# A change to a kernel

A Trainium2 kernel in raw Bass for eight cores. Each change is traced through the code before it is run; then its result is given, and at the end why.

## The inputs

From the reference program:

~~~python
D_MODEL = 1024
BATCH = 1
SEQ = 512
DEPTH = 1
N_META = 16
N_HEADS = 16
N_KV_HEADS = 4
HEAD_DIM = 64
Q_GROUP = N_HEADS // N_KV_HEADS
WINDOW = 128
BLOCK = 128
SSM_WIDTH = D_MODEL // 2
SSM_GROUP_CH = 16
SSM_GROUPS = SSM_WIDTH // SSM_GROUP_CH
SSM_STATE = 64
N_DIR = 2
DT_MIN = 1e-3
DT_MAX = 1e-1
D_FF = 2816
EPS = 1e-6
NEG = -1e30
ATTN_Q = N_HEADS * HEAD_DIM
ATTN_KV = N_KV_HEADS * HEAD_DIM
SPLITS = [ATTN_Q, ATTN_Q + ATTN_KV, ATTN_Q + 2 * ATTN_KV,
          ATTN_Q + 2 * ATTN_KV + SSM_WIDTH,
          ATTN_Q + 2 * ATTN_KV + SSM_WIDTH + D_MODEL]
IN_COLS = ATTN_Q + 2 * ATTN_KV + SSM_WIDTH + 2 * D_MODEL
kernel_name = "hybrid_s5_swa_macaron_encoder"
~~~

## The kernel

This version passes the check below. Parts that the changes do not touch are left out, as marked.

~~~python
import math
from contextlib import ExitStack
import numpy as np
import concourse.bass as bass
from concourse import mybir
F32 = mybir.dt.float32
F32R = mybir.dt.float32r
ALU = mybir.AluOpType
ACT = mybir.ActivationFunctionType
AX = mybir.AxisListType
CORES = 8
P = 128
D = 1024
KD = D // P
SEQ, META = 512, 16
T = META + SEQ
OWN = SEQ // CORES
# ... lines 18 to 26 left out
HEADS, KVH, DH, QG = 16, 4, 64, 4
WINDOW = 128
AHEAD = OWN + WINDOW
BLOCKS = (T - WINDOW - AHEAD) // OWN + 1
KEYS = AHEAD + BLOCKS * META + WINDOW
KTILES = KEYS // P
FAR = 3e32
GROUPS, STATE, CH = 32, 64, 16
SSM = GROUPS * CH
KS = SSM // P
GB = P // CH
CHUNK = 8
NCH = T // CHUNK
OCH = OWN // CHUNK
# ... lines 41 to 51 left out
TILES = HEADS // 2
PW, UB, UA = 0, 18, 36
# ... lines 54 to 60 stand in the diff
    return half * (FH + KD) + FH + m
C_U = 2 * (FH + KD)
C_K = C_U + 2
C_V = C_K + 1
C_Q = C_V + 1
# ... lines 66 to 77 left out
B_DOWN2 = B_UP2 + UP2
ACC_BANK = [2, 3, 2, 3, 2, 3, 3, 1, 2, 3, 0, 1, 2] + [0, 1, 2, 3] * 2 + [0, 2, 1] + [0, 3]
# ... lines 80 to 86 stand in the diff
def up_block(p):
    return B_UP2 + (4 * (p // 2) + p % 2 + 2, 9, 10)[max(0, p - 3)]
SSM_AT, SSM_STAGES = 6, 7
MADE = [*range(1, KS), 0]
# ... lines 91 to 103 left out
    slot, before, last = [], [], {}
# ... lines 105 to 109 left out
        before.append(last.get(n, OPENED[n] if n in (S_HI, S_HI + 1, S_X) else None))
# ... lines 111 to 119 left out
class Chain:
    def __init__(self, eng, sem):
        self.eng, self.sem, self.n = eng, sem, 0
    def __call__(self, ins):
        self.n += 1
        ins.then_inc(self.sem, 1)
        self.eng.wait_ge(self.sem, self.n)
def after(eng, sem, n):
    if n > 0:
        eng.wait_ge(sem, n)
def build(nc, tokens, key_distance, ssm_mask, ffn1_norm, ffn1_w_gate, ffn1_w_up, ffn1_w_down, mix_norm, w_in,
# ... lines 131 to 133 left out
    with ExitStack() as ctx:
        def sb(name, shape, dt=F32, stack=ctx):
            return stack.enter_context(nc.sbuf_tensor(name, shape, dt))
        def sem(name):
            return ctx.enter_context(nc.semaphore(name))
# ... lines 139 to 144 left out
        def over_x(*shape):
            nonlocal at
            n = int(np.prod(shape))
            part = x_area[:, at:at + n]
            at += n
            dims = "abcd"[:len(shape)]
            return part.rearrange(f"p ({' '.join(dims)}) -> p {' '.join(dims)}", **dict(zip(dims, shape)))
        ev = over_x(2, 512)
        qT = over_x(2, QG, OWN)
        gsig = over_x(2 * KD, OWN)
        dist_area = over_x(T)
# ... lines 156 to 166 stand in the diff
        with ExitStack() as s0:
            wh = sb("wh", [P, 2, CW], F32R, s0)
        wh_slot = sb("wh_slot", [P, 2, CW])
        ident = sb("ident", [P, P])
# ... lines 171 to 174 left out
        own_group = sb("own_group", [P, GB, CH])
# ... lines 176 to 178 left out
        expo = sb("expo", [P, 1])
        first_copy = sb("first_copy", [P, 1])
# ... lines 181 to 186 stand in the diff
        sums = sb("sums", [P, 2 * GB * PCH])
        ssum, sq = sums[:, 0:T], sums[:, T:2 * T]
        y1 = sums[:, 640:640 + KS * OWN]
# ... lines 190 to 192 left out
        raw_row = diag[:].rearrange("p t n -> p (t n)")
        c_raw = raw_row[:, 0:2 * P].rearrange("p (q n) -> p q n", q=2)
        b_raw = raw_row[:, 2 * P:4 * P].rearrange("p (q g c) -> p q g c", q=2, g=GB)
        PS = ctx.enter_context(nc.psum_tensor("PS", [P, 8, 512], F32))
        made = ExitStack()
        w1 = sb("w1", [P, 2, GB, P], stack=made)
        kern = sb("kern", [P, 2, GB, CHUNK, CH], stack=made)
        with ExitStack() as s1:
# ... lines 201 to 220 stand in the diff
        power_tmp = [kern_row[:, (4 + q) * P:(5 + q) * P] for q in (0, 1)]
        with ExitStack() as s2:
            w1b = [w1[:]]
            W = kern[:].rearrange("p q g s c -> p (q g s c)").rearrange("p (n g t k) -> p n g t k", n=4, g=GB, t=CHUNK)
            scan_tmp = sb("scan_tmp", [P, 4, GB, NCH], stack=s2)
            ta, tb = scan_tmp[:, 0:2], scan_tmp[:, 2:4]
# ... lines 227 to 238 stand in the diff
            negm = sb("negm", [P, TILES], stack=s2)
# ... lines 240 to 248 stand in the diff
            sb("to_kern", [P, 2 * GB * P], stack=s2)
            xk = [sb(f"xk_{n}", [P, KD, P], F32R, s2) for n in ("hi", "lo")]
        with ExitStack() as s2:
            more_in = sb("more_in", [P, 2, CW], stack=s2)
            arg = sb("arg", [P, KS * OWN], stack=s2)
# ... lines 254 to 262 left out
            rstd_o = sb("rstd_o", [P, 1], stack=s2)
# ... lines 264 to 275 stand in the diff
        consts_made, lam_dt, lam_tr = sem("consts_made"), sem("lam_dt"), sem("lam_tr")
        act_small, act_small_done, powers_ready = sem("act_small"), sem("act_small_done"), sem("powers_ready")
        dve_chain, pool_chain = sem("dve_chain"), sem("pool_chain")
        w_loaded = [sem(f"w_loaded{slot}") for slot in range(N_SLOTS)]
        w_hi, w_lo, chunk_done = sem("w_hi"), sem("w_lo"), sem("chunk_done")
        half_loaded = sem("half_loaded")
        x_tr, x_copied = sem("x_tr"), sem("x_copied")
        norms = [{k: sem(f"{k}_{n}") for k in ("sq_ready", "xh_ready", "sum_ready", "xl_ready", "ssq_mm", "var_ready",
                                               "rcol_ready", "diag_ready", "bcast_mm", "rstd_ready")} for n in (0, 1)]
# ... lines 285 to 302 stand in the diff
                             "pv_mm", "yas_ready", "dist_in"))
        glu_sig, ysf_ready, mg_ready = (sem(n) for n in ("glu_sig", "ysf_ready", "mg_ready"))
        own = [{k: sem(f"own_{k}_{n}") for k in ("sq_ready", "ssq_mm", "var_ready", "rstd_ready", "xn_ready")}
               for n in (2, 3)]
        silu2, gg2 = sem("silu2"), sem("gg2")
        down2_half, bcast_o_mm, stored = sem("down2_half"), sem("bcast_o_mm"), sem("stored")
        block = ctx.enter_context(nc.Block())
        F, B = slice(0, STATE), slice(STATE, P)
# ... lines 311 to 331 left out
        def of_keys(row):
            blocks = row[..., AHEAD:KEYS - WINDOW].rearrange("p (b n) -> p b n", n=META)
            return row[..., 0:AHEAD], blocks, row[..., KEYS - WINDOW:KEYS]
        def words(c):
            return FH * P if c < C_U and c % (FH + KD) >= FH else CW
# ... lines 337 to 343 stand in the diff
                return ring[:, n]
# ... lines 345 to 364 left out
        def _(sp):
            def weight_chunk(c, parts, first_half=None):
                if BEFORE[c] is not None:
                    sp.wait_ge(chunk_done, BEFORE[c] + 1)
                elif S_ADDED <= SLOT[c] < S_HI:
                    all_kept(sp)
                elif S_MORE <= SLOT[c] < S_SCAN:
                    sp.wait_ge(sin_mm, 2 * KS)
                elif S_SCAN <= SLOT[c] < S_KEYS:
                    sp.wait_ge(y_mm, KS)
# ... lines 375 to 380 left out
                for dst, src in parts:
                    sp.dma_start(dst, src).then_inc(w_loaded[SLOT[c]], LOAD // len(parts))
                if c == DIST_AFTER:
                    for b in (0, 1):
                        for dst, src in zip(of_keys(dist[b * OWN:(b + 1) * OWN, :]), key_pieces(key_distance)):
                            sp.dma_start(dst, src).then_inc(dist_in, 16)
# ... lines 387 to 446 left out
        def _(pool):
            step = Chain(pool, pool_chain)
            def tt(o, x0, x1, op):
                step(pool.tensor_tensor(o, x0, x1, op))
# ... lines 451 to 572 left out
            for i in range(KS):
# ... lines 574 to 578 left out
                pool.dma_start(phase_dram[MADE[i]], sums[:]).then_inc(phase_kept, 16)
# ... lines 580 to 591 stand in the diff
                step(pool.tensor_copy(decay[:, par],
                                      prm[:, R8, i * GB:(i + 1) * GB].unsqueeze(2).to_broadcast([P, GB, NCH])))
                pool.memset(decay[:, par, :, 0:1], 0.0).then_inc(decay_ready, 1)
            def input_kernel_in(i):
                after(pool, sin_mm, 2 * i - 2)
                pool.dma_start(w1b[i % 2].rearrange("p q g n -> p (q g n)"), w1_dram[i]).then_inc(w1_in[i % 2], 16)
# ... lines 598 to 606 stand in the diff
                    pool.tensor_copy(c_pair[:, n, :, 0::2, :],
                                     cT[:, MADE.index(i), n].rearrange("p (j q c) -> p j q c", j=GB // 2, q=2))
                pool.tensor_scalar(c_pair[:, 2, :, 0::2, :],
                                   cT[:, MADE.index(i), 1].rearrange("p (j q c) -> p j q c", j=GB // 2, q=2),
                                   -1.0, None, ALU.mult).then_inc(c_paired, 1)
            token_rstd(1)
            pool.wait_ge(chunk_done, C_U)
# ... lines 614 to 640 stand in the diff
                pool.tensor_tensor(rstd_o[:], var_o[:], expo[:], ALU.pow).then_inc(s["rstd_ready"], 1)
        @block.tensor
        def _(pe):
# ... lines 644 to 709 left out
            def ssm_kernels(c):
                banks = ssm_banks(c)
# ... lines 712 to 724 left out
            def ssm_lags(c, h):
                banks = ssm_banks(c)
# ... lines 727 to 824 left out
            for j in (0, 1):
                c = C_U + j
                chunk_ready(c)
                for t in (0, 1):
# ... lines 829 to 832 left out
                    stand(2 * bt, c, t, KD, xh, xl, norms[1]["xl_ready"] if bt == 0 else None, every=2
                          ).then_inc(chunk_done if t else u_mm, 1)
# ... lines 835 to 840 left out
            for a in (0, 1):
                pe.wait_ge(u_ready, a + 1)
                stand(2 * a, C_K, a, KD, xh, xl, every=2).then_inc(chunk_done if a else k_mm, 1)
# ... lines 844 to 859 left out
            def own_chunk(n, k):
# ... lines 861 to 866 left out
                wide(ACC_BANK[b:b + 2], c, lambda j: xo[:, j, :], k).then_inc(chunk_done, 1)
            def ssm_input(i):
                par = i % 2
                after(pe, w1_in[par], 16 * ((i + 1) // 2))
                pe.wait_ge(u_in[i // 2], 16 * CHUNK)
                after(pe, sin_ev, 6 * i)
                for ri, bank in ((0, 6), (1, 0)):
                    for g in range(GB):
                        for part in (F, B):
                            ins = pe.matmul(PS[part, bank + g // 4, (g % 4) * NCH:(g % 4 + 1) * NCH],
# ... lines 877 to 894 stand in the diff
                        for j in range(GB // 2):
# ... lines 896 to 911 stand in the diff
                if t == 0:
                    pe.wait_ge(sin_ev, 6 * KS)
                after(pe, biased, t - 3)
                q = qT[part, a, 2 * rp:2 * rp + 2, :].rearrange("p r n -> p (r n)")
                for dst, keys in zip(of_keys(PS[:, score_bank(t), 0:KEYS]), key_pieces(kT[part, a])):
                    ins = pe.matmul(dst, q, keys, start=True, stop=True)
                ins.then_inc(s_mm, 1)
            def turn_probs(t):
                pe.wait_ge(p_ready, t + 1)
                after(pe, pt_act, t)
                for j in range(KTILES):
                    ins = pe.transpose(PS[:, 7, tile(j)], sc[:, t % 3, tile(j)], ident[:])
                ins.then_inc(t_mm, 1)
# ... lines 925 to 931 stand in the diff
                    for r in (0, 1):
                        own = slice(r * OWN, (r + 1) * OWN)
                        ins = pe.matmul(PS[own, 4, t * OWN:(t + 1) * OWN], vt[:, j, dims], pt[:, t % 2, j, own],
                                        start=j == 0, stop=j == KTILES - 1)
                ins.then_inc(pv_mm, 1)
            pe.wait_ge(u_ready, KS)
# ... lines 938 to 947 left out
            ins.then_inc(chunk_done, 1)
# ... lines 949 to 966 left out
            own_chunk(2, 0)
# ... lines 968 to 978 stand in the diff
                    values(t - 1)
# ... lines 980 to 983 left out
                if t == TILES - 2:
                    pe.wait_ge(z_ready, 1)
                    pe.wait_ge(gates_ev, 4)
                    chunk_ready(C_GLU)
                    stream(ACC_BANK[B_GLU], C_GLU, lambda j: z[:, j * OWN:(j + 1) * OWN], KS, True, True
                           ).then_inc(chunk_done, 1)
# ... lines 990 to 993 left out
            pe.wait_ge(biased, TILES)
            for k in range(4):
                chunk_ready(C_BA + k)
                wide(ACC_BANK[B_BA:B_BA + 2], C_BA + k, lambda j: yas[:, j, :], k).then_inc(chunk_done, 1)
            pe.wait_ge(ysf_ready, 1)
            for n in (0, 1):
                b = B_BS + n
                chunk_ready(C_BS + n)
                stream(ACC_BANK[b], C_BS + n, lambda j: ysf[:, j, :], KS, True, True).then_inc(chunk_done, 1)
                turn(B_BA + n)
            turn(B_BS)
            for k in range(4):
                pe.wait_ge(mg_ready, k // 2 + 1)
                chunk_ready(C_OUT + k)
                wide(ACC_BANK[B_OUT:B_OUT + 2], C_OUT + k, lambda j: mg[:, j // 4, 0, j % 4, :], k).then_inc(chunk_done, 1)
# ... lines 1009 to 1012 left out
            def up_sum_squares():
                pe.wait_ge(own[0]["sq_ready"], 1)
                for a in (0, 1):
                    ins = pe.matmul(PS[a * OWN:(a + 1) * OWN, 5, 0:1], ssq_o[:], ones[:, 0:1], start=True, stop=True)
                ins.then_inc(own[0]["ssq_mm"], 1)
# ... lines 1018 to 1023 left out
            for n in range(6):
                b = B_UP2 + (2 * n if n < 4 else 4 + n)
                banks = ACC_BANK[b:b + 2] if n < 4 else (ACC_BANK[b], ACC_BANK[B_UP2 + UP2 - 1])
                for k in range(4):
# ... lines 1028 to 1031 left out
                    if n == 0 and k % 2 == 0:
                        pe.wait_ge(own[0]["xn_ready"], k // 2 + 1)
# ... lines 1034 to 1067 left out
            for h, part in enumerate(HALVES):
                pe.wait_ge(own[1]["sq_ready"], h + 1)
                for k in range(part.start, part.stop):
                    ins = pe.matmul(PS[0:OWN, 5, 0:1], sqo[:, k, :], ones[:, 0:1], start=k == 0, stop=k == KD - 1)
            ins.then_inc(own[1]["ssq_mm"], 1)
            pe.wait_ge(own[1]["rstd_ready"], 1)
# ... lines 1074 to 1076 left out
        def _(act):
            def tn(k):
                return prm[:, k]
            def split_hi(c):
                after(act, chunk_done, c - 1)
                act.wait_ge(w_loaded[SLOT[c]], LOAD * FILLS[c])
                act.activation(hi(c)[:, 0:words(c)], raw(c)[:, 0:words(c)], ACT.Copy).then_inc(w_hi, 1)
            def evacuate(b):
                if b == B_DOWN2:
                    act.wait_ge(down2_half, 1)
                else:
                    act.wait_ge(chunk_done, BLOCK_END[b] + 1)
                after(act, tr_mm, b - 1)
                dst, src = ev[:, b % 2], PS[:, ACC_BANK[b], :]
                if b < B_GATE:
                    dst = dst.rearrange("p (r b d) -> p r b d", b=2, r=QG)
                    src = src.rearrange("p (b r d) -> p r b d", b=2, r=QG)
                act.activation(dst, src, ACT.Copy).then_inc(ev_ready, 1)
# ... lines 1095 to 1102 left out
            def rstd_out(n):
                act.wait_ge(norms[n]["bcast_mm"], 1)
                act.activation(rstd_b[:, 0:FULL * P], PS[:, 6, :], ACT.Copy)
                act.activation(rstd_b[:, FULL * P:T], PS[:, 7, 0:REST], ACT.Copy).then_inc(norms[n]["rstd_ready"], 1)
            def ssm_kernels(c, stages):
                banks = ssm_banks(c)
                for i, stage in ssm_slots(c):
# ... lines 1110 to 1115 left out
                    if stage == 4:
                        act.wait_ge(w1t_mm, i + 1)
                        after(act, w1_kept, 16 * i)
                        for ri in (0, 1):
                            act.activation(w1[:, ri].rearrange("p (a g) n -> p a (g n)", a=2),
                                           PS[:, banks[2 * ri]:banks[2 * ri] + 2, :], ACT.Copy).then_inc(w1_ev, 1)
                    if stage == 6:
# ... lines 1123 to 1131 stand in the diff
                    for n, g in enumerate((mix_norm[0], ffn2_norm[0], final_norm)):
                        act.dma_start(gains[:, n + 1, :], g.rearrange("(k p) -> p k", p=P)).then_inc(const_loaded, 16)
# ... lines 1134 to 1140 left out
            def up_step(f):
# ... lines 1142 to 1144 left out
                if f == 0:
                    act.wait_ge(lam_tr, 1)
                    act.activation(prm[:, LR:LI + 1].rearrange("p q g -> p (q g)"), PS[:, 5, 0:2 * GROUPS], ACT.Copy)
                    act.activation(tn(DT), PS[:, 5, 2 * GROUPS:3 * GROUPS], ACT.Exp).then_inc(act_small_done, 1)
# ... lines 1149 to 1156 left out
                if f == FH:
                    act.wait_ge(chunk_done, c_down(0, KD - 1) + 1)
                act.activation(gh[:, f % FH, :], t2[:, b], ACT.Copy).then_inc(gh_ready, 1)
# ... lines 1160 to 1174 left out
            for k in range(KD):
# ... lines 1176 to 1178 left out
                if k == 3:
                    act.wait_ge(half_loaded, 16)
                    act.activation(hi(0)[:, 0:KD * P], raw(0)[:, 0:KD * P], ACT.Copy).then_inc(w_hi, 1)
                if k == 6:
                    act.wait_ge(w_loaded[SLOT[0]], LOAD)
                    act.activation(hi(0)[:, KD * P:CW], raw(0)[:, KD * P:CW], ACT.Copy).then_inc(w_hi, 1)
# ... lines 1185 to 1197 left out
            def regroup_out(i):
                act.wait_ge(u_ready, i + 1)
                act.dma_start(u_dram[i].rearrange("g c s k -> (g c) (s k)"),
                              uT[:, i].rearrange("p s k -> p (s k)")).then_inc(u_out[i // 2], 16)
            def regroup_in(later):
                gs = slice(later * 2 * GB, (later + 1) * 2 * GB)
                act.wait_ge(u_out[later], 32)
                for s in range(CHUNK):
                    act.dma_start(U[s * CH:(s + 1) * CH, gs, :],
                                  u_dram.rearrange("b g c s k -> s c (b g) k")[s][:, gs, :]).then_inc(u_in[later], 16)
# ... lines 1208 to 1218 left out
            def state_inputs(i):
                after(act, sx_ready, i - 1)
                for ri, bank in ((0, 6), (1, 0)):
                    act.wait_ge(sin_mm, 2 * i + ri + 1)
                    def src(part):
                        return PS[part, bank:bank + 2, 0:4 * NCH].rearrange("p a (g k) -> p a g k", g=4)
                    def dst(part, cols):
                        return sin_[part, i % 2, ri, :, cols].rearrange("p (a g) k -> p a g k", a=2)
                    act.activation(dst(F, slice(0, NCH - OCH)), src(F)[:, :, :, OCH:NCH], ACT.Copy).then_inc(sin_ev, 1)
                    act.activation(dst(F, slice(NCH - OCH, NCH)), src(F)[:, :, :, 0:OCH], ACT.Copy).then_inc(sin_ev, 1)
                    act.activation(dst(B, slice(None, None, -1)), src(B), ACT.Copy).then_inc(sin_ev, 1)
            def queries(a):
                act.wait_ge(tr_mm, a + 1)
                act.activation(qT[:, a].rearrange("p r n -> p (r n)"), PS[:, 4, TR_COL[a]:TR_COL[a] + QG * OWN], ACT.Copy,
                               scale=DH ** -0.5).then_inc(q_ready, 1)
            def gates_out(n):
# ... lines 1235 to 1249 stand in the diff
                act.activation(row, row, ACT.Exp, bias=negm[:, t:t + 1], accum_out=rs[:, t:t + 1])
                act.activation(sk[:, t:t + 1], sk[:, t:t + 1], ACT.Exp).then_inc(exp_done, 1)
            def values_out():
                act.wait_ge(rk_mm, 1)
                act.wait_ge(chunk_done, C_V + 1)
                act.activation(rcol[:, FULL + 1:FULL + 3], PS[:, 5, 256:258], ACT.Copy).then_inc(rk_ready, 1)
# ... lines 1256 to 1267 left out
            queries(1)
# ... lines 1269 to 1279 stand in the diff
                if t == 2:
# ... lines 1281 to 1286 left out
                act.activation(pt[:, t % 2].rearrange("p j n -> p (j n)"), PS[:, 7, 0:KEYS], ACT.Copy).then_inc(pt_act, 1)
                if t == 1:
                    act.wait_ge(gelu_arg, 1)
                    act.activation(arg[:], arg[:], ACT.Exp, scale=-GELU_SCALE).then_inc(gelu_exp, 1)
# ... lines 1291 to 1293 left out
            act.activation(yas[:], PS[:, 4, :].rearrange("p (m n) -> p m n", m=KD), ACT.Copy).then_inc(yas_ready, 1)
            act.wait_ge(tr_mm, B_GLU + 1)
            act.activation(sig[:].rearrange("p b n -> p (b n)"), PS[:, 5, KS * OWN:2 * KS * OWN], ACT.Sigmoid).then_inc(glu_sig, 1)
# ... lines 1297 to 1307 left out
        def _(ve):
            link = Chain(ve, dve_chain)
            def as_f32(ap):
                return ap.bitcast(F32)
            def tt(o, x0, x1, op):
                link(ve.tensor_tensor(o, x0, x1, op))
# ... lines 1314 to 1328 left out
            def norm_step(n, k):
# ... lines 1330 to 1332 left out
                if n == 1:
                    ve.wait_ge(s["sum_ready"], k + 1)
                    ve.tensor_tensor(ssum, ssum, sq, ALU.add).then_inc(s["sum_ready"], 1)
# ... lines 1336 to 1339 left out
            def token_var(n):
# ... lines 1341 to 1343 left out
                ve.tensor_scalar(var[0:REST, FULL:FULL + 1], PS[0:REST, 4, FULL:FULL + 1], 1.0 / D, EPS,
                                 ALU.mult, ALU.add).then_inc(s["var_ready"], 1)
# ... lines 1346 to 1355 left out
            def ssm_setup():
# ... lines 1357 to 1359 left out
                link(ve.reciprocal(prm[:, DEN], prm[:, DEN]))
# ... lines 1361 to 1371 stand in the diff
                gs = slice(MADE[i] * GB, (MADE[i] + 1) * GB)
                ve.wait_ge(ssm_in, i * 128 + 128)
                after(ve, lag_mm, i)
                coef = [prm[:, k, gs].unsqueeze(2).to_broadcast([P, GB, CH]) for k in (CR, CI)]
                cmul([bb[:, 0], bb[:, 1]], coef, [b_raw[:, 0], b_raw[:, 1]],
                     [tmp[:, q, 0:P].rearrange("p (g c) -> p g c", g=GB) for q in (0, 1)])
                link(ve.tensor_scalar(bb[:, 2], bb[:, 1], -1.0, None, ALU.mult))
                for odd in (0, 1):
                    for ri in (0, 1):
                        ins = ve.tensor_copy(bb_pair[:, ri, odd::2, odd, :], bb[:, 2 * ri, odd::2, :])
# ... lines 1382 to 1393 stand in the diff
                gs = slice(MADE[i] * GB, (MADE[i] + 1) * GB)
                after(ve, phase_kept, 16 * i)
# ... lines 1396 to 1500 left out
            for half in (0, 1):
                for f in range(half * FH, (half + 1) * FH):
                    up_step(f)
                if half == 1:
                    ve.wait_ge(phase_kept, 16 * KS)
# ... lines 1506 to 1515 left out
            def u_tile(bt):
# ... lines 1517 to 1521 left out
                ins.then_inc(u_ready, 1)
            ve.wait_ge(u_mm, 1)
            u_tile(0)
            ve.wait_ge(chunk_done, C_U + 1)
# ... lines 1526 to 1536 left out
            ve.wait_ge(chunk_done, C_U + 2)
# ... lines 1538 to 1542 left out
            for a in (0, 1):
                if a:
                    ve.wait_ge(chunk_done, C_K + 1)
# ... lines 1546 to 1549 left out
            def scan(i):
                par = i % 2
# ... lines 1552 to 1557 stand in the diff
                for q, t in ((0, ta), (1, tb)):
                    link(ve.tensor_tensor_scan(states[:, q].rearrange("p g k -> p (g k)"),
                                               decay[:, par].rearrange("p g k -> p (g k)"),
                                               t[:, 0].rearrange("p g k -> p (g k)"), 0.0, ALU.mult, ALU.add))
# ... lines 1562 to 1570 left out
                ins.then_inc(sx_ready, 1)
                ve.wait_ge(sx_ready, i + 1)
                if i == 0:
                    ve.wait_ge(chunk_done, C_V + 1)
                after(ve, y_mm, i)
                power = [cpw[:, q, i * GB:(i + 1) * GB].unsqueeze(3).to_broadcast([P, GB, CHUNK, OCH]) for q in (0, 1)]
                state = [sx[:, par, r].unsqueeze(2).to_broadcast([P, GB, CHUNK, OCH]) for r in (0, 1)]
                for n, (q, r) in enumerate(((0, 0), (1, 1), (0, 1), (1, 0))):
                    ins = ve.tensor_tensor(W[:, n], power[q], state[r], ALU.mult)
# ... lines 1580 to 1591 stand in the diff
                ve.wait_ge(s_mm, t + 1)
                after(ve, t_mm, t - 2)
                link(ve.scalar_tensor_tensor(out=sc[:, t % 3], in0=dist, scalar=negslope[:, t:t + 1],
                                             in1=PS[:, score_bank(t), 0:KEYS], op0=ALU.mult, op1=ALU.add))
                ve.sem_inc(biased, 1)
# ... lines 1597 to 1610 left out
            for t in range(TILES):
                normalised(t)
# ... lines 1613 to 1621 stand in the diff
                    ve.tensor_scalar(arg[:], arg[:], -EXP_RANGE / GELU_SCALE, None, ALU.max).then_inc(gelu_arg, 1)
                if t == 2:
                    ve.wait_ge(gelu_exp, 1)
                    ts(arg[:], arg[:], 1.0, ALU.add)
                    link(ve.reciprocal(arg[:], arg[:]))
                    ve.tensor_tensor(z[:], y1, arg[:], ALU.mult).then_inc(z_ready, 1)
# ... lines 1628 to 1630 left out
            for h in (0, 1):
# ... lines 1632 to 1635 left out
                ve.tensor_tensor(mg[:, h, 0], mg[:, h, 0], mg[:, h, 1], ALU.add).then_inc(mg_ready, 1)
# ... lines 1637 to 1640 left out
            def own_var(n, tokens_in):
                ve.wait_ge(own[n]["ssq_mm"], 1)
                ve.tensor_scalar(var_o[0:tokens_in], PS[0:tokens_in, 5, 0:1], 1.0 / D, EPS, ALU.mult, ALU.add
                                 ).then_inc(own[n]["var_ready"], 1)
            for h, part in enumerate(HALVES):
# ... lines 1646 to 1648 left out
                own_gained(0, part).then_inc(own[0]["xn_ready"], 1)
            link(ve.tensor_tensor(sqo[:], h_own[:], h_own[:], ALU.mult))
            ve.tensor_reduce(ssq_o[:], sqo[:].rearrange("p k n -> p n k"), AX.X, ALU.add).then_inc(own[0]["sq_ready"], 1)
# ... lines 1652 to 1659 left out
            def evacuate(j):
                b = B_UP2 + j
                ve.wait_ge(chunk_done, BLOCK_END[b] + 1)
                ve.wait_ge(tr_mm, b - 1)
                ve.wait_ge(own[0]["rstd_ready"], 1)
# ... lines 1665 to 1709 left out
    for core in range(CORES):
# ... lines 1711 to 1722 left out
~~~

## The check

Each version is built for the chip and then run in the instruction-level simulator with its race detector on. The run must end, and the outputs must be finite and agree with the reference within bounds. A version can fail by a data race, a semaphore race, a deadlock, NaN or inf, wrong values, a read of memory that it has not written, or a refusal by the build. The simulator fills memory that was never written with NaN and refuses most reads of bytes that still belong to an earlier tile.

## Change 1, to the kernel above

~~~diff
--- before.py
+++ after.py
@@ -54,7 +54,7 @@
 LR, LI, DT, A_, TH, NR, R_, RH, AC, E1, EXPA, SINH, COSM1, ER = range(UA, UA + 14)
 CR, CI, LBR, LBI, X_, DEN, COS, SINR, M0, M1, U2I, R8 = range(UA + 18, UA + 30)
 PRM_ROWS = 66
-KEPT_AT = 20304
+KEPT_AT = 20040
 def c_up(f):
     return (f // FH) * (FH + KD) + f % FH
 def c_down(half, m):
@@ -80,7 +80,7 @@
 TR_BANK = [4, 4, 2, 3, 2, 3, 5, 6, 7, 6, 7, 4, 5] + [4, 5, 6, 7] * 2 + [4, 6, 5] + [6, 7]
 BLOCK_END = ([C_Q + 3] * 2 + [C_GATE + 3] * 2 + [C_GATE + 7] * 2 + [C_GLU] + [C_BA + 3] * 2 + [C_BS, C_BS + 1]
              + [C_OUT + 3] * 2 + [C_UP2 + c for c in (3, 3, 7, 7, 11, 11, 15, 15, 19, 23, 23)] + [C_END - 1] * 2)
-Y_BANK = [5, 7]
+LAGS = 2 * CHUNK - 1
 TR_COL = [0, 256, 0, 0, 0, 0, 256, 256, 256, 0, 0, 0, 0] + [0] * UP2 + [0, 0]
 def gate_block(p):
     return B_UP2 + (4 * (p // 2) + p % 2, 8, 10)[max(0, p - 3)]
@@ -156,11 +156,9 @@
         dist = dist_area[:, 0:KEYS]
         xn = dist_area[:, 0:KD * OWN].rearrange("p (k n) -> p k n", k=KD)
         sc = over_x(3, KEYS)
-        y_row = over_x(2, 4 * P)
-        pt = y_row[:, :, 0:KEYS].rearrange("p t (j n) -> p t j n", n=P)
-        u_own = over_x(GROUPS, OCH)
-        row_pick = over_x(4, OCH)
-        group_pick = over_x(4)
+        probs_area = over_x(2 * 4 * P)
+        pt = probs_area[:, 0:2 * KEYS].rearrange("p (t j n) -> p t j n", t=2, n=P)
+        k_odd = probs_area[:, 0:LAGS * 4 * CH].rearrange("p (l q c) -> p l q c", l=LAGS, q=4)
         with ExitStack() as s0:
             ring = sb("ring", [P, SLOTS, CW], stack=s0)
         ring_lo = sb("ring_lo", [P, SLOTS, CW], F32R)
@@ -181,6 +179,7 @@
         negslope = sb("negslope", [P, TILES])
         negsink = sb("negsink", [P, TILES])
         prm = sb("prm", [P, PRM_ROWS, GROUPS])
+        group_pick = sb("group_pick", [P, 4])
         prm_slot = prm[:, 0:2 * GROUPS].rearrange("p r g -> p (r g)")
         mask = sb("mask", [P, NCH])
         h_own = sb("h_own", [P, KD, OWN])
@@ -201,20 +200,22 @@
             hT = sb("hT", [P, KD, T], stack=s1)
             gh = sb("gh", [P, FH, T], F32R, s1)
             gl = sb("gl", [P, FH, T], F32R, s1)
-            lag_row = sb("lag_row", [P, P + 15 * CH], stack=s1)
+            sb("to_lags", [P, KEPT_AT - 19936], stack=s1)
+            lags = sb("lags", [P, KS, LAGS, CH], stack=s1)
             cT = sb("cT", [P, KS, 2, P], stack=s1)
             cpw = sb("cpw", [P, 2, GROUPS, CHUNK], stack=s1)
             t1 = sb("t1", [P, 2, T], stack=s1)
             t2 = sb("t2", [P, 2, T], stack=s1)
             bb = sb("bb", [P, 3, GB, CH], stack=s1)
             bb_pair = sb("bb_pair", [P, 2, GB, 2, CH], stack=s1)
-            bpw = sb("bpw", [P, 2, GROUPS, CHUNK], stack=s1)
             tmp = sb("tmp", [P, 2, GB * PCH], stack=s1)
         with ExitStack() as s1:
             sb("to_gh", [P, KD * T], stack=s1)
             x_nat = sb("x_nat", [P, FULL + 1, D], stack=s1)
         w1_row = w1[:].rearrange("p q g n -> p (q g n)")
-        lag0, krow = lag_row[:, 0:P], lag_row[:, P:P + 15 * CH]
+        lag0 = raw_row[:, 4 * P:5 * P]
+        bpw = prm[:, 0:2 * CHUNK].rearrange("p r g -> p (r g)").rearrange("p (q g k) -> p q g k", q=2, g=GROUPS)
+        bpw_made = tmp[:].rearrange("p q k -> p (q k)")[:, 0:2 * GROUPS * CHUNK]
         kern_row = kern[:].rearrange("p q g s c -> p (q g s c)")
         lam_raw = kern_row[0:GROUPS, 0:3 * P].rearrange("g (q d p) -> g q d p", q=3, d=2)
         dt_raw = kern_row[0:GROUPS, 3 * P:3 * P + 2]
@@ -227,12 +228,15 @@
             uT = scan_tmp[:].rearrange("p q g k -> p (q g k)").rearrange("p (b s k) -> p b s k", b=KS, s=CHUNK)
             U = sb("U", [P, GROUPS, NCH], stack=s2)
             w1b.append(sb("w1b", [P, 2, GB, P], stack=s2)[:])
-            toep = sb("toep", [P, 2, GB, P], stack=s2)
+            k_even = sb("k_even", [P, LAGS, 4, CH], stack=s2)
+            uo = sb("uo", [P, KS, CHUNK, OCH], stack=s2)
+            c_pair = sb("c_pair", [P, 3, GB // 2, 3, CH], stack=s2)
             eb = sb("eb", [P, 2, 2, GB, PCH], stack=s2)
             decay = sb("decay", [P, 2, GB, NCH], stack=s2)
             sin_ = sb("sin_", [P, 2, 2, GB, NCH], stack=s2)
             tu = sb("tu", [P, 2, 2, GB, OCH], stack=s2)
             sx = sb("sx", [P, 2, 2, GB, OCH], stack=s2)
+            sb("to_keys", [P, KEPT_AT - 20008], stack=s2)
             kT = sb("kT", [P, 2, T], stack=s2)
             vt = sb("vt", [P, KTILES, KVH * DH], stack=s2)
             mx = sb("mx", [P, TILES], stack=s2)
@@ -240,9 +244,6 @@
             sk = sb("sk", [P, TILES], stack=s2)
             rs = sb("rs", [P, TILES], stack=s2)
             den = sb("den", [P, TILES], stack=s2)
-            sb("to_lag_row", [P, KEPT_AT - 20264], stack=s2)
-            sb("over_cT", [P, KS * 2 * P + 2 * GROUPS * CHUNK], stack=s2)
-            c_pair = sb("c_pair", [P, 3, GB // 2, 3, CH], stack=s2)
         xo = sums[:, 0:KD * OWN].rearrange("p (k n) -> p k n", k=KD)
         made.close()
         with ExitStack() as s2:
@@ -264,12 +265,11 @@
             sb("to_w1b", [P, 2 * GROUPS * NCH - 3664], stack=s2)
             more = sb("more", [P, MORE - 1, CW], stack=s2)
             ggs = sb("ggs", [P, KF, OWN], stack=s2)
-            sb("to_kT", [P, 480], stack=s2)
+            sb("to_kT", [P, 540], stack=s2)
             keys_slot = sb("keys_slot", [P, CW], stack=s2)
             added = sb("added", [P, ADDED - 1, CW], stack=s2)
         w1_dram = nc.dram_tensor("w1_kept", [KS, P, 2 * GB * P], F32, kind="Internal").ap()
         phase_dram = nc.dram_tensor("phase_kept", [KS, P, 2 * GB * PCH], F32, kind="Internal").ap()
-        toep_dram = nc.dram_tensor("toep_kept", [KS, CHUNK, CH, GB, P], F32, kind="Internal").ap()
         u_dram = nc.dram_tensor("u_regroup", [KS, GB, CH, CHUNK, NCH], F32, kind="Internal").ap()
         x_loaded = [sem("x_loaded0"), sem("x_loaded1")]
         gain_loaded, const_loaded, lam_loaded = (sem(n) for n in ("gain_loaded", "const_loaded", "lam_loaded"))
@@ -285,18 +285,17 @@
         gate_mm, gate_scaled, silu_done, up_scaled, gg_ready, gh_ready, gl_ready, down_added = (sem(n) for n in (
             "gate_mm", "gate_scaled", "silu_done", "up_scaled", "gg_ready", "gh_ready", "gl_ready", "down_added"))
         (ssm_in, ct_mm, ct_ev, bb_ready, w1t_ready, w1t_mm, w1_ev, phase_ready, kernels_ready, lag_mm, lag_ev,
-         krow_ev, lag0_ready, w1_kept, phase_kept, toep_kept) = (sem(n) for n in (
+         krow_ev, lag0_ready, w1_kept, phase_kept) = (sem(n) for n in (
             "ssm_in", "ct_mm", "ct_ev", "bb_ready", "w1t_ready", "w1t_mm", "w1_ev", "phase_ready", "kernels_ready",
-            "lag_mm", "lag_ev", "krow_ev", "lag0_ready", "w1_kept", "phase_kept", "toep_kept"))
+            "lag_mm", "lag_ev", "krow_ev", "lag0_ready", "w1_kept", "phase_kept"))
         u_mm, u_ready, k_mm, k_ready, v_ready = (sem(n) for n in ("u_mm", "u_ready", "k_mm", "k_ready", "v_ready"))
         u_out, u_in = ([sem(f"{n}{i}") for i in (0, 1)] for n in ("u_out", "u_in"))
         xo_ready, q_ready = sem("xo_ready"), sem("q_ready")
-        w1_in, toep_in, phase_in = ([sem(f"{n}{par}") for par in (0, 1)] for n in ("w1_in", "toep_in", "phase_in"))
+        w1_in, phase_in = ([sem(f"{n}{par}") for par in (0, 1)] for n in ("w1_in", "phase_in"))
         decay_ready, c_paired, ahead_ready = sem("decay_ready"), sem("c_paired"), sem("ahead_ready")
-        (sin_mm, sin_ev, sx_ready, u_own_ready, y_mm, y_rows, y_turned, y_ev, gelu_arg, gelu_exp, z_ready, picks_made
-         ) = (sem(n) for n in (
-            "sin_mm", "sin_ev", "sx_ready", "u_own_ready", "y_mm", "y_rows", "y_turned", "y_ev", "gelu_arg", "gelu_exp",
-            "z_ready", "picks_made"))
+        (sin_mm, sin_ev, sx_ready, uo_ready, y_mm, y_ev, gelu_arg, gelu_exp, z_ready) = (sem(n) for n in (
+            "sin_mm", "sin_ev", "sx_ready", "uo_ready", "y_mm", "y_ev", "gelu_arg", "gelu_exp",
+            "z_ready"))
         ev_ready, tr_mm, gates_ev, gates_sig = sem("ev_ready"), sem("tr_mm"), sem("gates_ev"), sem("gates_sig")
         (s_mm, biased, negm_ready, exp_done, p_ready, t_mm, pt_act, xk_ready, rk_mm, rk_ready, pv_mm, yas_ready, dist_in) = (
             sem(n) for n in ("s_mm", "biased", "negm_ready", "exp_done", "p_ready", "t_mm", "pt_act", "xk_ready", "rk_mm", "rk_ready",
@@ -337,7 +336,8 @@
         def all_kept(eng):
             for s, n in ((w1_kept, KS - 1), (phase_kept, KS)):
                 eng.wait_ge(s, 16 * n)
-            eng.wait_ge(toep_kept, 16 * CHUNK * KS)
+            eng.wait_ge(krow_ev, 2 * KS)
+            eng.wait_ge(lag0_ready, KS)
         def raw(c):
             n = SLOT[c]
             if n < S_ADDED:
@@ -580,12 +580,6 @@
                 if i < KS - 1:
                     pool.wait_ge(w1_ev, 2 * i + 2)
                     pool.dma_start(w1_dram[MADE[i]], w1_row).then_inc(w1_kept, 16)
-                pool.wait_ge(krow_ev, 2 * i + 2)
-                pool.wait_ge(lag0_ready, i + 1)
-                for s in range(CHUNK):
-                    c0 = (CHUNK - 1 - s) * CH
-                    pool.dma_start(toep_dram[MADE[i], s].rearrange("c g n -> g c n"), krow[:, c0:c0 + P]
-                                   ).then_inc(toep_kept, 16)
             def spread_decay(i):
                 par = i % 2
                 after(pool, sx_ready, i - 1)
@@ -598,9 +592,11 @@
             def phases_in(i):
                 after(pool, sx_ready, i - 1)
                 pool.dma_start(eb[:, i % 2].rearrange("p q g k -> p (q g k)"), phase_dram[i]).then_inc(phase_in[i % 2], 16)
-            def toep_read(i):
+            def lag_blocks(i):
                 after(pool, y_mm, i - 1)
-                pool.dma_start(toep[:, i % 2], toep_dram[i].rearrange("s c g n -> (s c) g n")).then_inc(toep_in[i % 2], 16)
+                pool.tensor_tensor((k_even[:], k_odd)[i % 2],
+                                   lags[:, MADE.index(i)].unsqueeze(2).to_broadcast([P, LAGS, 4, CH]),
+                                   group_pick[:].unsqueeze(1).unsqueeze(3).to_broadcast([P, LAGS, 4, CH]), ALU.mult)
             def pair_c(i):
                 after(pool, y_mm, i)
                 for n in (0, 1):
@@ -614,27 +610,27 @@
             all_kept(pool)
             phases_in(0)
             input_kernel_in(1)
-            toep_read(0)
             phases_in(1)
-            toep_read(1)
             spread_decay(0)
             spread_decay(1)
+            step(pool.tensor_tensor(group_pick[:], own_group[:, 0:4, 0], own_group[:, 4:8, 0], ALU.add))
             step(pool.memset(c_pair[:], 0.0))
+            lag_blocks(0)
             pair_c(0)
+            pool.wait_ge(u_ready, KS)
+            pool.tensor_copy(uo[:], uT[:, :, :, 0:OCH]).then_inc(uo_ready, 1)
             input_kernel_in(2)
             pool.wait_ge(chunk_done, C_V + 1)
-            for s in u_in:
-                pool.wait_ge(s, 16 * CHUNK)
-            pool.tensor_copy(u_own, U[:, :, 0:OCH]).then_inc(u_own_ready, 1)
+            lag_blocks(1)
             input_kernel_in(3)
             phases_in(2)
             spread_decay(2)
-            toep_read(2)
             pair_c(1)
             phases_in(3)
             spread_decay(3)
-            toep_read(3)
+            lag_blocks(2)
             pair_c(2)
+            lag_blocks(3)
             pair_c(3)
             for s in own:
                 pool.wait_ge(s["var_ready"], 1)
@@ -877,18 +873,17 @@
                                             w1b[par][:, ri, g, part], U[:, i * GB + g, :], start=True, stop=True)
                     ins.then_inc(sin_mm, 1)
             def ssm_output(i):
-                par = i % 2
-                pe.wait_ge(toep_in[par], 16 * (i // 2 + 1))
-                pe.wait_ge(u_own_ready, 1)
-                for h in (0, 1):
-                    four = slice(4 * h, 4 * h + 4)
-                    q = 2 * par + h
-                    pe.matmul(PS[q * 32:(q + 1) * 32, Y_BANK[i // 2], :],
-                              u_own[:, i * GB + 4 * h:i * GB + 4 * h + 4, :].rearrange("p g k -> p (g k)"),
-                              toep[:, par, four, :].rearrange("p g n -> p (g n)"), start=True, stop=True)
                 if i == 0:
+                    pe.wait_ge(uo_ready, 1)
                     pe.wait_ge(q_ready, 2)
                 pe.wait_ge(c_paired, i + 1)
+                for lag in (0, *range(1 - CHUNK, 0), *range(1, CHUNK)):
+                    n, t0, s0 = CHUNK - abs(lag), max(lag, 0), max(-lag, 0)
+                    for h in (0, 1):
+                        part = slice(h * OWN, (h + 1) * OWN)
+                        pe.matmul(PS[part, 4, i * OWN + t0 * OCH:i * OWN + (t0 + n) * OCH],
+                                  (k_even[:], k_odd)[i % 2][part, lag + CHUNK - 1].rearrange("p q c -> p (q c)"),
+                                  uo[part, i, s0:s0 + n, :].rearrange("p s k -> p (s k)"), start=lag == 0, stop=False)
                 pe.wait_ge(ahead_ready, i + 1)
                 for m in (0, 1):
                     for n, c in enumerate((0, 0, 1, 2)):
@@ -896,16 +891,8 @@
                             ins = pe.matmul(PS[2 * CH * j:2 * CH * (j + 1), 4, i * OWN:(i + 1) * OWN],
                                             c_pair[:, c, j, m:m + 2, :].rearrange("p q c -> p (q c)"),
                                             W[:, n, 2 * j + m].rearrange("p t k -> p (t k)"),
-                                            start=m == 0 and n == 0, stop=m == 1 and n == 3)
+                                            start=False, stop=m == 1 and n == 3)
                 ins.then_inc(y_mm, 1)
-            def turn_y(n):
-                pe.wait_ge(y_rows, n + 1)
-                for t in range(CHUNK):
-                    for h in (0, 1):
-                        o = PS[h * OWN:(h + 1) * OWN, 5, n * P:(n + 1) * P].rearrange("p (r t k) -> p r t k", r=2, t=CHUNK)
-                        ins = pe.matmul(o[:, :, t, :], y_row[:, n, t * 4 * CH:(t + 1) * 4 * CH], row_pick[:, h::2, :],
-                                        start=True, stop=True)
-                ins.then_inc(y_turned, 1)
             def scores(t):
                 a, b, rp = t // 4, t // 2 % 2, t % 2
                 part = slice(b * DH, (b + 1) * DH)
@@ -925,7 +912,7 @@
             def values(t):
                 a, b = t // 4, t // 2 % 2
                 if t == 0:
-                    pe.wait_ge(y_ev, 2)
+                    pe.wait_ge(y_ev, 1)
                 pe.wait_ge(pt_act, t + 1)
                 dims = slice((2 * a + b) * DH, (2 * a + b + 1) * DH)
                 for j in range(KTILES):
@@ -968,11 +955,8 @@
             ssm_output(2)
             scores(2)
             own_chunk(2, 1)
-            turn_y(0)
             ssm_output(3)
             for t in range(TILES):
-                if t == 0:
-                    turn_y(1)
                 if t + 3 < TILES:
                     scores(t + 3)
                 if t:
@@ -1123,9 +1107,8 @@
                         act.wait_ge(lag_mm, i + 1)
                         after(act, lag0_ready, i)
                         act.activation(lag0, PS[:, banks[2], 0:P], ACT.Copy).then_inc(lag_ev, 1)
-                        after(act, toep_kept, 16 * CHUNK * i)
                         for dr, dst, src in ((0, 0, CH), (1, 8 * CH, 0)):
-                            act.activation(krow[:, dst:dst + 7 * CH], PS[:, banks[dr], src:src + 7 * CH], ACT.Copy
+                            act.activation(lags[:, i].rearrange("p l c -> p (l c)")[:, dst:dst + 7 * CH], PS[:, banks[dr], src:src + 7 * CH], ACT.Copy
                                            ).then_inc(krow_ev, 1)
             def late_constants():
                 with nc.allow_non_contiguous_dma("gains and parameters, a few KB"):
@@ -1235,15 +1218,9 @@
                 act.wait_ge(tr_mm, B_GATE + n + 1)
                 act.activation(gsig[:, 4 * n:4 * (n + 1), :].rearrange("p m n -> p (m n)"),
                                PS[:, TR_BANK[B_GATE + n], 0:4 * OWN], ACT.Copy).then_inc(gates_ev, 1)
-            def y_out(n):
-                act.wait_ge(y_mm, 2 * n + 2)
-                act.wait_ge(picks_made, 1)
-                for g in range(4):
-                    ins = act.activation(y_row[:, n, :].rearrange("p (t g c) -> p g t c", t=CHUNK, g=4)[:, g],
-                                         PS[:, Y_BANK[n], g * P:(g + 1) * P].rearrange("p (t c) -> p t c", t=CHUNK),
-                                         ACT.Copy, scale=group_pick[:, g:g + 1])
-                ins.then_inc(y_rows, 1)
-                act.activation(y1[:, n * P:(n + 1) * P], PS[:, 4, n * P:(n + 1) * P], ACT.Copy).then_inc(y_ev, 1)
+            def y_out():
+                act.wait_ge(y_mm, KS)
+                act.activation(y1, PS[:, 4, 0:KS * OWN], ACT.Copy).then_inc(y_ev, 1)
             def exps(t):
                 act.wait_ge(negm_ready, t + 1)
                 row = sc[:, t % 3, :]
@@ -1269,11 +1246,10 @@
             state_inputs(3)
             evacuate(B_GATE)
             evacuate(B_GATE + 1)
-            y_out(0)
             gates_out(0)
             gates_out(1)
             exps(0)
-            y_out(1)
+            y_out()
             for t in range(TILES):
                 if t + 1 < TILES:
                     exps(t + 1)
@@ -1361,11 +1337,13 @@
                 tt(prm[:, CR], prm[:, CR], prm[:, DEN], ALU.mult)
                 tt(prm[:, CI], prm[:, CI], prm[:, DEN], ALU.mult)
                 pw = table(PW)
+                by_state = bpw_made.rearrange("p (q g k) -> p q g k", q=2, g=GROUPS)
                 for q in (0, 1):
                     for dst, part, order in ((cpw, F, slice(1, 9)), (cpw, B, slice(8, 0, -1)),
-                                             (bpw, F, slice(7, None, -1)), (bpw, B, slice(0, 8))):
+                                             (by_state, F, slice(7, None, -1)), (by_state, B, slice(0, 8))):
                         ins = ve.tensor_copy(dst[part, q].rearrange("p g i -> p i g"), pw[q][part, order])
                 link(ins)
+                link(ve.tensor_copy(bpw, by_state))
             halves = [slice(h * GB // 2, (h + 1) * GB // 2) for h in (0, 1)]
             t4 = [tmp[:, q, 0:GB * P // 2].rearrange("p (g s c) -> p g s c", g=GB // 2, s=CHUNK) for q in (0, 1)]
             def b_bar(i):
@@ -1382,12 +1360,11 @@
                 ins.then_inc(bb_ready, 1)
             def own_lag0(i):
                 ve.wait_ge(lag_ev, i + 1)
-                after(ve, toep_kept, 16 * CHUNK * i)
                 own = tmp[:, 0, 0:P]
                 tt(own, lag0, own_group[:].rearrange("p g c -> p (g c)"), ALU.mult)
                 link(ve.scalar_tensor_tensor(out=own, in0=ident[:], scalar=dskip[:, MADE[i]:MADE[i] + 1], in1=own, op0=ALU.mult,
                                              op1=ALU.add))
-                ve.tensor_reduce(krow[:, 7 * CH:8 * CH], own.rearrange("p (g c) -> p c g", g=GB), AX.X, ALU.add
+                ve.tensor_reduce(lags[:, i, CHUNK - 1, :], own.rearrange("p (g c) -> p c g", g=GB), AX.X, ALU.add
                                  ).then_inc(lag0_ready, 1)
                 ve.wait_ge(lag0_ready, i + 1)
             def phases(i):
@@ -1552,6 +1529,8 @@
                 ve.wait_ge(sin_ev, 6 * (i + 1))
                 ve.wait_ge(phase_in[par], 16 * (i // 2 + 1))
                 ve.wait_ge(decay_ready, i + 1)
+                if i == 0:
+                    ve.wait_ge(uo_ready, 1)
                 e = [eb[:, par, q, :, 0:NCH] for q in (0, 1)]
                 states = sin_[:, par]
                 cmul([ta[:, 0], tb[:, 0]], e, [states[:, 0], states[:, 1]], [ta[:, 1], tb[:, 1]], conj=True)
@@ -1580,12 +1559,6 @@
                 ins.then_inc(ahead_ready, 1)
             for i in range(KS):
                 scan(i)
-                if i == 0:
-                    ve.wait_ge(chunk_done, C_V + 1)
-                    picks = ident[:].rearrange("p (q g k) -> p q g k", q=4, g=4)
-                    ve.tensor_reduce(row_pick, picks.rearrange("p q g k -> p q k g"), AX.X, ALU.add)
-                    ve.tensor_reduce(group_pick, picks.rearrange("p q g k -> p g q k"), AX.XY, ALU.add
-                                     ).then_inc(picks_made, 1)
             ve.wait_ge(dist_in, 96)
             link(ve.tensor_scalar(negsink[:], negsink[:], -1.0, None, ALU.mult))
             def maxima(t):
@@ -1613,9 +1586,7 @@
                 if t + 2 < TILES:
                     maxima(t + 2)
                 if t == 1:
-                    ve.wait_ge(y_ev, 2)
-                    ve.wait_ge(y_turned, 2)
-                    tt(y1, y1, PS[:, 5, 0:KS * OWN], ALU.add)
+                    ve.wait_ge(y_ev, 1)
                     tt(arg[:], y1, y1, ALU.mult)
                     link(ve.scalar_tensor_tensor(out=arg[:], in0=arg[:], scalar=1.0 / GELU_CUBIC, in1=y1, op0=ALU.add,
                                                  op1=ALU.mult))
~~~

### Trace

1. The hunks in order.
   - `KEPT_AT` goes from 20304 to 20040; `Y_BANK` goes and `LAGS` = 15 comes.
   - In x_area, `y_row`, `u_own` and the picks give way to `probs_area`, `pt` and `k_odd`; `group_pick` becomes its own tensor.
   - `lags` replaces `lag_row`, `lag0` moves into `raw_row`, and `bpw` moves into `prm`.
   - `toep` becomes `k_even`, `uo` and a moved `c_pair`; the pads `to_keys` and `to_kT` change.
   - `toep_dram` and its semaphores go, `uo_ready` comes, and `all_kept` waits on `krow_ev` and `lag0_ready`.
   - Pool stops writing Toeplitz rows and runs `lag_blocks`, the pick and the `uo` copy.
   - PE runs 15 lags by 2 halves into bank 4; `turn_y` goes.
   - ACT writes `lags`, with one `y_out`. DVE has the `bpw` copy, `own_lag0`, a wait in `scan(0)`, and no `y_turned` add.

2. Sizes. KEYS = 192 + 4·16 + 128 = 384. `k_odd` is 15·4·16 = 960 words and `pt` is 768, both within the 1024 of `probs_area`. They overlap. ACT writes `pt` only after `t_mm`, and the transposes stand on PE behind `ssm_output(3)`. The Trainium skill has MATMULs completing in program order, so `k_odd` has been read by then.

3. Scratch layout from the base of `w1`, in words, with `w1` + `kern` = 4096. The old code gives PCH = 72 from its own pad: 8320 + 2304 + 1056 + 2112 + 256 + 256 + 1056 + 768 + 40 + 40 = 16208 = 20304 − 4096. The new s2, relative to 4096, runs: scan_tmp to 2112, U to 4224, w1b to 6272, k_even to 7232, uo to 7488, c_pair to 8064, eb to 10368, decay to 11424, sin_ to 13536, tu to 13792, sx to 14048, pad 32 to 14080, kT to 15136, vt to 15904, statistics to 15944. In s1, hT + gh + gl = 4224 + 2·5808 = 15840, and pad 104 gives `lags` at 15944. The two meet exactly, so nothing in s2 covers `lags`, `cT` or `cpw`.

4. Do later weight slots cover live bytes? With CW = 2048, `more` starts at 8320, which is w1b's start; its first slot ends at 10368, where `k_even` starts. Then 8320 + 8192 + 1408 + 540 = 18460 for `keys_slot`, past sx's end at 18144. `added` starts at 20508, and its second slot at 22556, just past cpw's end at 22536. The pad of 540 is what puts that slot clear. Slots over `lags` and `cT` start under waits in left-out lines, so nothing printed shows a fault. s1 ends 184 words later than before, 736 bytes; the total cannot be formed.

5. Who fills `lags`? ACT writes lags 0..6 and 8..14 from the kernel banks (`krow_ev`, two per i), and DVE reduces lag 7 (`lag0_ready`). `all_kept(pool)` waits for 8 and 4 before any read. Stage i holds block `MADE[i]`, and the read takes `MADE.index(i)`: block 0 reads slot 3, block 1 reads slot 0. The indices agree.

6. `lag0` is `raw_row` columns 512..639, beside b_raw ending at 512. ACT waits `after(act, lag0_ready, i)` before overwriting it and DVE waits `lag_ev`. The width of `diag` is left out; norm use of a fifth token tile (FULL + 1) is consistent with 640.

7. `bpw` covers `prm` rows 0..15, which hold the PW table. Are those powers destroyed before use? The copies into cpw and `by_state` precede `link(ins)`, which waits, and only then does the final copy write the rows. `by_state` takes 512 of tmp's 1152 words. Whether later left-out phase code reads PW rows is not printed; the phase tables have their own places at UB and UA. R8 is row 65, outside the overwritten rows.

8. `group_pick` sums groups 0..3 and 4..7 of `own_group`, so entry q is 1 where (p//16) mod 4 = q. `step` waits for it. In `lag_blocks` both operands broadcast to [P,15,4,16], three free dimensions in SBUF, legal on Pool.

9. Buffer reuse: `lag_blocks(2)` waits y_mm ≥ 1, so block 0 has finished with k_even. `lag_blocks(3)` waits y_mm ≥ 2, so block 1 has finished with k_odd. `k_odd` is first written after `chunk_done` C_V+1, the same point as the old `u_own` write into that area. There is no increment on `lag_blocks`; does PE see it finished? `pair_c(i)` follows it on Pool and its last instruction increments `c_paired`. Each Q7 core runs its queue in order and completion needs all eight cores, so `c_paired` ≥ i+1 covers the block too.

10. `uo` copies own columns of uT after u_ready = 4. DVE overwrites uT through ta and tb in `scan(0)`; the new `ve.wait_ge(uo_ready, 1)` stands before `cmul`. Pool reaches the copy without needing a scan: `pair_c(0)` and `lag_blocks(0)` wait on nothing, and kernel 1 and both spreads have non-positive thresholds. `input_kernel_in(2)`, needing sin_mm 2, comes later. No cycle appears.

11. The sum. The old row s starts at (7−s)·16, column t·16+c, hence lag index t−s+7. The new index is lag+7. Lag 0: 64 columns, t0 = s0 = 0. Lag −7: n = 1, t0 = 0, s0 = 7, 8 columns. Lag 7: t0 = 7, s0 = 0. Half h contracts partitions 64h..64h+63 into output partitions 64h..64h+63 with (q c) order, which is y's channel order.

12. Accumulation. Lag 0 alone has start, once per half, covering quadrants 0–1 and 2–3 over all 64 columns. The skill's PSUM page says it clears that whole bank per quadrant, but blocks are done one after another, so only finished groups lose bits. The c_pair products then add with start False and stop at the end. The halves are different row tiles in one bank; the page's measured collisions are in one bank × quadrant, and these use disjoint quadrants.

13. Drain. ACT's `y_out` waits y_mm 4 and copies 256 columns; `values(0)` and GELU wait y_ev 1. ACT reaches it after `exps(0)`, which needs scores(0) and DVE maxima, neither needing y_ev. y_mm 4 needs c_paired 4 (Pool after y_mm 3) and ahead_ready 4, all reachable. Removed `turn_y` reads have no remaining user.

14. Weighing: no certain fault emerges. The riskiest new access is the `uo` read of uT before the scans reuse it, closed by the `uo_ready` wait in `scan(0)`. The remaining doubt is unseen users of the PW rows and slot waits. The forecast is a pass.

Verdict before the run: it passes the check (chance of passing: 77 in 100).

### Result

The version failed with a data race.

~~~text
PsumBankConflict: PSUM bank conflict (core 0): PE WRITE(PS) and the earlier DVE READ(PS) both use PSUM bank 0, partitions 0-31, and nothing orders them: the earlier instruction is DVE instruction #496 and engine PE is only synchronized with DVE instructions through #494.
Prior Instruction I-7331 : DVE TensorScalarPtr wait:S[s_mm]>=1 out=[dt.float32@x_area_set+3088:[[6400, 128], [1, 384]]] in=[dt.float32@x_area_set+2560:[[6400, 128], [1, 384]], dt.float32@negslope_set:[[8, 128], [1, 1]], dt.float32@PS_set:[[4096, 128], [1, 384]]] op0=AluOpType.mult reverse0=False op1=AluOpType.add reverse1=False apply_transpose=False is_tensor_scalar_addr=False is_scalar_tensor_tensor=True is_tensor_tensor_scan=False negate_second_output=False  update:S[dve_chain]++1
Current Instruction I-5307 :  PE Matmult out=[dt.float32@PS_set:[[4096, 128], [1, 192]]] in=[dt.float32@kT_set+67584:[[1056, 64], [1, 192]], dt.float32@x_area_set+410752:[[6400, 64], [1, 128]]] start_tensor_calc=True stop_tensor_calc=True tile_size=(64, 128) tile_position=(64, 0) 
~~~

## Trying a fix

PE writes PSUM bank 0 while DVE instruction #496 may still read it; PE knows DVE only through #494. #496 is `maxima(0)`: it waits `s_mm` >= 1 and takes `negslope` column 0. The matmul reads `kT` from partition 64 and `qT` at word 410752 - 64*6400 = 1152 = 1024 + 128, so a = 0, b = 1, rp = 1: `scores(3)`. Its `after(pe, biased, t - 3)` waits for nothing at t = 3. Before the change, `turn_y(1)` stood before it and waited for `y_rows` 2, which ACT raised after `exps(0)`, hence after `negm_ready` 1 and `maxima(0)`. Deleting `turn_y(1)` removed that order. Tiles 0 and 3 share a bank, so tile t likely needs `biased` t - 2. Putting that count in `scores` covers every call and needs no new semaphore.

~~~diff
--- before.py
+++ after.py
@@ -899,5 +899,5 @@
                 if t == 0:
                     pe.wait_ge(sin_ev, 6 * KS)
-                after(pe, biased, t - 3)
+                after(pe, biased, t - 2)
                 q = qT[part, a, 2 * rp:2 * rp + 2, :].rearrange("p r n -> p (r n)")
                 for dst, keys in zip(of_keys(PS[:, score_bank(t), 0:KEYS]), key_pieces(kT[part, a])):
~~~

`scores(3)` now waits for `biased` 1, raised after the linked read has completed. DVE needs only `scores(0)`, `dist_in` and the four scans for it, and `ssm_output(3)` already stands before `scores(3)`, so no cycle appears. Later calls wait for `maxima(t - 3)`, likely already implied by `turn_probs(t - 4)`. Space and increments do not change. The main risk is another order that `turn_y` gave silently, such as `gates_out` before the next gate blocks, or a slot wait in left-out lines. Chance of passing: 77 in 100.

The patched version passed the check.

The passing run confirms that `scores(3)` now stands behind DVE's read of bank 0 and that the longer wait closes no cycle; it was not run on a chip. The patch cures the fault: a tile waits for the bias of the tile three before it, and the change stays whole. That `turn_probs(t - 4)` already implied the later waits, and that every tile repeats its bank after three, rests on left-out lines.

## Why change 1 failed

The rule is in the code's bank reuse and on the Trainium skill's PSUM page: a PE write and a DVE read that overlap on one bank × quadrant raise `PSUM_COLLISION`, with wrong data. `after` emits no wait for a threshold of 0, so before the change only the `y_rows` wait in `turn_y(1)` protected tile 3. With `t - 2` the signal comes after `link` has waited for the DVE read. A chip is exposed too (not run).

The trace in hindsight. Step 13 is where it went wrong: "Removed `turn_y` reads have no remaining user." It checked the data that `turn_y` produced, not the wait `pe.wait_ge(y_rows, n + 1)` that left with it. The same step wrote that `y_out` comes after `exps(0)`, which needs the maxima, so the link was at hand. What PE still waits on in `ssm_output(3)`, `c_paired` and `ahead_ready`, reaches only DVE's scans. Step 13 names `scores(0)`, but no step computed the wait inside `scores`.

Step 4 gives a position for `keys_slot` and starts for `more` and `added` that rest on sizes, `MORE` among them, that are not printed; those sums were not established. Step 12 cites the measured collisions per quadrant but leaves out the same page's quoted tiling guide, which bars different row tiles from one bank at the same time without naming quadrants; the runs did not report that pair, and the patched version keeps it. Step 14 therefore ranked the `uo` read as riskiest on an incomplete list.

To carry over. When a change deletes a block from an engine's queue, list every wait in it, follow each back to what it ordered indirectly, and recheck each later reuse of a PSUM bank or other buffer that could have rested on that order, computing its own wait threshold at the first reuse.
